# A change to a kernel

A Trainium2 kernel in Tile. Each change is traced through the code before it is run; then its result is given, and at the end why.

## The inputs

From the reference program:

~~~python
D_MODEL = 1024
BATCH = 1
SEQ = 1024
DEPTH = 1
DEC_BATCH = 1
DEC_SEQ = 2048
PAST_LEN = 128
GRID_W = 64
NA_HEADS = 8
NA_HEAD_DIM = 64
NA_WIDTH = NA_HEADS * NA_HEAD_DIM
WIN_R = 8
WIN_C = 16
Q_BLOCK_C = 16
K_BLOCK_C = 32
DN_HEADS = 4
DN_HEAD_DIM = 128
DN_WIDTH = DN_HEADS * DN_HEAD_DIM
CONV_K = 5
CHUNK = 64
N_DIR = 2
EPS = 1e-6
PROJ_SIZES = (3 * NA_WIDTH, NA_WIDTH, 3 * DN_WIDTH, DN_WIDTH, N_DIR * DN_HEADS, N_DIR * DN_HEADS, D_MODEL, D_MODEL)
D_IN = 3 * NA_WIDTH + NA_WIDTH + 3 * DN_WIDTH + DN_WIDTH + 2 * N_DIR * DN_HEADS + 2 * D_MODEL
kernel_name = "hybrid_natten_gdn_encoder"
_drawn_inputs = setup_inputs
def setup_inputs(seed: int = 0) -> dict:
    key = jax.random.key(seed)
    ks = jax.random.split(key, 14)
    nrm = jax.random.normal
    x_prompt = nrm(ks[0], (BATCH, SEQ, D_MODEL), jnp.float32)
    x_sample = nrm(ks[1], (DEC_BATCH, DEC_SEQ, D_MODEL), jnp.float32)
    norm_g = 1.0 + 0.02 * nrm(ks[2], (DEPTH, D_MODEL), jnp.float32)
    w_in = nrm(ks[3], (DEPTH, D_MODEL, D_IN), jnp.float32) * D_MODEL ** -0.5
    attn_q_norm_g = 1.0 + 0.02 * nrm(ks[4], (DEPTH, NA_HEAD_DIM), jnp.float32)
    attn_k_norm_g = 1.0 + 0.02 * nrm(ks[5], (DEPTH, NA_HEAD_DIM), jnp.float32)
    attn_rpb = 0.02 * nrm(ks[6], (DEPTH, NA_HEADS, 2 * WIN_R - 1, 2 * WIN_C - 1), jnp.float32)
    dn_conv_w = nrm(ks[7], (DEPTH, CONV_K, 3 * DN_WIDTH), jnp.float32) * CONV_K ** -0.5
    dn_a_log = jnp.log(jax.random.uniform(ks[8], (DEPTH, N_DIR, DN_HEADS), jnp.float32, minval=1.0, maxval=16.0))
    dt = jnp.exp(jax.random.uniform(ks[9], (DEPTH, N_DIR, DN_HEADS), jnp.float32,
                                    minval=math.log(1e-3), maxval=math.log(1e-1)))
    dn_dt_bias = dt + jnp.log(-jnp.expm1(-dt))
    dn_norm_g = 1.0 + 0.02 * nrm(ks[10], (DEPTH, DN_HEAD_DIM), jnp.float32)
    w_branch_a = nrm(ks[11], (DEPTH, NA_WIDTH, D_MODEL), jnp.float32) * NA_WIDTH ** -0.5
    w_branch_b = nrm(ks[12], (DEPTH, DN_WIDTH, D_MODEL), jnp.float32) * DN_WIDTH ** -0.5
    w_out = nrm(ks[13], (DEPTH, D_MODEL, D_MODEL), jnp.float32) * D_MODEL ** -0.5
    return {"x_prompt": x_prompt, "x_sample": x_sample, "norm_g": norm_g, "w_in": w_in,
            "attn_q_norm_g": attn_q_norm_g, "attn_k_norm_g": attn_k_norm_g, "attn_rpb": attn_rpb,
            "dn_conv_w": dn_conv_w, "dn_a_log": dn_a_log, "dn_dt_bias": dn_dt_bias, "dn_norm_g": dn_norm_g,
            "w_branch_a": w_branch_a, "w_branch_b": w_branch_b, "w_out": w_out}
def setup_inputs(seed=0):
    import zlib
    import numpy as np
    out = dict(_drawn_inputs(seed))
    spreads = {}
    factors = {'norm_g': 5.43,
     'attn_q_norm_g': 8.0,
     'attn_k_norm_g': 8.0,
     'attn_rpb': 112.337,
     'dn_norm_g': 23.926}
    for name, (base, spread) in spreads.items():
        noise = np.random.default_rng([zlib.crc32(name.encode()), seed]).standard_normal(out[name].shape)
        drawn = base * np.exp(spread * noise) if base else spread * noise
        out[name] = __import__('jax').numpy.asarray(drawn.astype(out[name].dtype))
    for name, factor in factors.items():
        out[name] = (out[name] * factor).astype(out[name].dtype)
    return out
~~~

## The kernel

This version passes the check below. Parts that the changes do not touch are left out, as marked.

~~~python
from contextlib import ExitStack
import numpy as np
import concourse.bass as bass
import concourse.tile as tile
from concourse import bass_isa, mybir
F32 = mybir.dt.float32
F16 = mybir.dt.float16
BF16 = mybir.dt.bfloat16
I32 = mybir.dt.int32
AF = mybir.ActivationFunctionType
ALU = mybir.AluOpType
AX = mybir.AxisListType
PSUM = bass.MemoryType.PSUM
DRAM = bass.MemoryType.DRAM
MUL, ADD, SUB, MAX, MIN = ALU.mult, ALU.add, ALU.subtract, ALU.max, ALU.min
D = 1024
# ... lines 17 to 19 left out
BLK = 512
NB = 6
# ... lines 22 to 34 left out
def emit(nc, tc, x_prompt, x_sample, norm_g, w_in, attn_q_norm_g, attn_k_norm_g, attn_rpb, dn_conv_w, dn_a_log,
         dn_dt_bias, dn_norm_g, w_branch_a, w_branch_b, w_out, cst, y_prompt, y_sample):
    class Pinned:
        def __init__(self, eng, on=False):
# ... lines 39 to 41 left out
        def __getattr__(self, name):
            f = getattr(self.eng, name)
            def call(*a, **k):
# ... lines 45 to 52 left out
                if self.on:
                    if self.last is not None:
                        tc.add_manual_dep(i.ins, self.last.ins.name,
# ... lines 56 to 60 left out
    V, S, G, T, SY = (Pinned(e) for e in (nc.vector, nc.scalar, nc.gpsimd, nc.tensor, nc.sync))
    win = w_in[0]
    def pool(name, bufs=1, side=None, space=None):
        kw = {}
        if space is not None:
            kw["space"] = space
        if side is not None:
            kw["side"] = side
        p = tc.tile_pool(name=name, bufs=bufs, **kw)
        return p, p.__enter__()
    def close(p):
        p.__exit__(None, None, None)
# ... lines 73 to 85 left out
    def allmax(sm, m2, m, ps):
        n = m.shape[1]
        for a in range(0, n, ps[2]):
            c = min(ps[2], n - a)
            pm = ps[0].tile([128, ps[2], 128], F32, name="pm", tag=ps[1])
# ... lines 91 to 96 left out
        S.activation(hi, st, AF.Identity, scale=s)
        V.scalar_tensor_tensor(lo, in0=st, scalar=s, in1=hi, op0=MUL, op1=SUB)
    def gemm(ps, whi, wlo, hh, hl, kt=8, c0=0, c1=128, t0=0, t1=512):
# ... lines 100 to 103 left out
    HB = BLK // 2
    hdr = [dr.tile([128, 2, 2, 8, HB], F16, name=f"hdr{b}") for b in range(NB)]
    obd = [dr.tile([512, BLK], F32, name=f"obd{b}") for b in range(NB)]
    zad = [dr.tile([512, BLK], F32, name=f"zad{b}") for b in range(NB)]
    szd = [dr.tile([512, BLK], F32, name=f"szd{b}") for b in range(NB)]
    gtd = [dr.tile([16, 128, HB], F32, name=f"gtd{i}") for i in range(2 * NB)]
# ... lines 110 to 122 left out
    def deltanet():
        SLOTS, UNITS, MOST, FIRST, LAST = 7, 34.0, 3000, (0, 4), (3, 5)
        sm = opn("sm", bufs=4)
        dcp = opn("dcp")
        wdp = opn("wdp", bufs=8)
        slot = opn("slot", bufs=SLOTS)
        wk = opn("wk", bufs=2)
# ... lines 130 to 135 left out
        sn = 0
        later, mids, ends_ = {}, [], []
        gens = {c: [] for c in "SOIFHW"}
        def at(n, f, *a):
            later.setdefault(sn + n, []).append((f, a))
# ... lines 141 to 146 left out
        def advance(cs, most=None):
# ... lines 148 to 192 left out
        tiles = [t for p in range(5) for s in streams for t in s[p:p + 1]]
# ... lines 194 to 227 left out
        def load_x(g):
            xt = slot.tile([128, D], F32, name="xt", tag="IT")
# ... lines 230 to 259 left out
        def rows():
            def group(g):
                if x2:
                    xt, rs = x2.pop(0)
                else:
                    xt = load_x(g)
# ... lines 266 to 277 left out
        def rows_h():
            for n in range(1, 12):
# ... lines 280 to 283 left out
                for i in range(2):
                    while not ahead:
                        yield
                    g, xt = ahead.pop(0)
# ... lines 288 to 295 left out
        def factors(a, b, ts):
            n = b - a
            m3 = sm.tile([128, 3, 8], F32, name="wma", bufs=2)
            m, m2, p = (m3[:, i] for i in range(3))
# ... lines 300 to 302 left out
            for c in range(0, n, 4):
                pm = ps_tr.tile([128, 4, 128], F32, name="pm", tag="tr")
# ... lines 305 to 333 left out
            st = wk.tile([128, n, src.shape[1]], F32, name="wst", tag="xt", bufs=2)
# ... lines 335 to 358 left out
            t.st = slot.tile([128, 8, 128], F32, name="wst", tag=tag)
# ... lines 360 to 410 left out
        def weights(k):
# ... lines 412 to 418 left out
            for p in range(1, 5):
# ... lines 420 to 432 left out
                if p < 4:
                    for s in streams[4:]:
                        for _ in range(2):
                            if extra:
                                i, src = extra.pop(0)
# ... lines 438 to 452 left out
            m2 = sm.tile([128, 2], F32, name="am2", bufs=1)
# ... lines 454 to 456 left out
            m2 = sm.tile([128, 3], F32, name="am3", bufs=1)
# ... lines 458 to 460 left out
            for j, c in enumerate((QA, KA, VA)):
# ... lines 462 to 464 left out
                sts = [staged(win[:, c:c + 128], i) for i in range(2)]
# ... lines 466 to 476 left out
                t = ps_mm.tile([128, 2, HB], F32, name="pp", tag="mm")
# ... lines 478 to 500 left out
        def evacuate(t, n, pp):
# ... lines 502 to 511 left out
            th = wk.tile([128, HB], F32, name="thz", bufs=3)
# ... lines 513 to 524 left out
        def raw_tables(n, hj):
            pb = halfbank()[:, 0:32].rearrange("p (a b) -> p a b", a=2)
            for c in range(2):
                cs = slice(128 * c, 128 * c + 128)
# ... lines 529 to 538 left out
        def products():
            work, nxt, tabled = [], 0, 0
            while work or nxt < 60:
# ... lines 542 to 569 left out
                else:
                    t = x[0]
                    pp = halfbank()
# ... lines 573 to 585 left out
        def tables(u):
            be, al = ba[:, :, 0:8], ba[:, :, 8:16]
            def tl(name, bufs=3):
                return wk.tile([128, 8, 8], F32, name=name, bufs=bufs)
# ... lines 590 to 629 left out
            pr = ps_tr.tile([128, 128], F32, name="pr", tag="tr")
# ... lines 631 to 642 left out
        class Conv:
# ... lines 644 to 655 left out
            def silu(self):
                th = self.rv(0)
# ... lines 658 to 660 left out
        def operands(h, b):
# ... lines 662 to 679 left out
            done = lambda i: end(convdone.add, (6 * h + b, i))
# ... lines 681 to 785 left out
        def inverse(h, it):
# ... lines 787 to 789 left out
            X = wk.tile([128, 1056], F32, name="X", bufs=1)
            U = wk.tile([128, 1024], F32, name="YT", bufs=1)
            W = wk.tile([128, 704], F32, name="Yo", bufs=1)
            Xr, Ur = (t[:, 0:1024].rearrange("p (r k) -> p r k", r=32) for t in (X, U))
            for par in range(2):
                q = 64 * par
                SY.dma_start(X[q:q + 32, 0:1024], ed[0].rearrange("c b r k -> (c b) (r k)"))
# ... lines 797 to 801 left out
            V.memset(X[:, 0:1024:33], 1.0)
# ... lines 803 to 813 left out
            Xb = X.rearrange("p (b r) -> p b r", b=4)
            def mulsum(out, x, y, n):
                t = tmp[:, 0:n[0] * n[1] * n[2]].rearrange("p (a b c) -> p a b c", a=n[0], b=n[1])
                V.tensor_tensor(t, x, y, op=MUL)
                V.tensor_reduce(out, t, axis=AX.X, op=ADD)
# ... lines 819 to 823 left out
            for h2 in range(2):
                S.activation(A16[:, 8 * h2:8 * h2 + 8, 8 * h2:8 * h2 + 8], GD[:, h2], AF.Copy)
                for q in range(2):
                    ps, cs = slice(64 * q, 64 * q + 64), slice(8 + 4 * h2, 12 + 4 * h2)
                    S.activation(Y[ps, cs, 16 + 8 * h2:24 + 8 * h2], GD[ps, 2 + h2, q::2, :], AF.Copy)
# ... lines 829 to 841 left out
            for n, (c0, nc_, nk) in enumerate(((0, 4, 8), (4, 2, 16), (6, 2, 16))):
# ... lines 843 to 846 left out
            for n, (c0, nc_, i0) in enumerate(((0, 8, 8), (0, 4, 0), (4, 4, 0))):
# ... lines 848 to 858 left out
            RR = wk.tile([128, 2, 512], F32, name="RR", tag="X", bufs=1)
# ... lines 860 to 864 left out
            parts = []
            for order in ((0, 0), (1, 1)), ((0, 1), (1, 0)):
                l = []
                for bi, d in order:
# ... lines 869 to 875 left out
                    l.append(u)
                parts.append(l)
            for l in parts:
# ... lines 879 to 925 left out
            for l in parts:
                Z = wk.tile([128, 4, 32], F32, name="Z", bufs=1)
# ... lines 928 to 933 left out
                Z2 = wk.tile([128, 4, 64], F32, name="Z2", bufs=1)
# ... lines 935 to 940 left out
        visits, live, chains = {}, set(), [0]
        SS = {}
        def chain(h, prompt, d):
            blocks = [4, 5] if prompt else [0, 1, 2, 3]
            if d:
                blocks.reverse()
            cs = [(b, c) for b in blocks for c in (range(4) if d == 0 else range(3, -1, -1))]
            e, key = 4 * d + h, (prompt, d)
            for n, (b, c) in enumerate(cs):
                while (h, b // 2) not in invdone:
# ... lines 951 to 954 left out
                P, IT = o.P[:, d], o.IT[:, d]
                first_chunk, last_chunk, first_visit = n == 0, n == len(cs) - 1, d == o.d0
                while not first_visit and not o.seen[o.d0] & 1 << c:
# ... lines 958 to 960 left out
                t = wk.tile([128, 128], F32, name="t", bufs=3)
                if not first_chunk:
# ... lines 963 to 965 left out
                    V.scalar_tensor_tensor(t, in0=pk[:, 0], scalar=col(tb.egc), in1=o.V[:, c, :], op0=MUL, op1=SUB)
# ... lines 967 to 970 left out
                if not last_chunk:
                    vn2 = wk.tile([128, 128], F32, name="vn2", bufs=3)
                    S.activation(vn2, pk[:, 0], AF.Identity, scale=col(tb.nbeg))
                vn = wk.tile([128, 128], F32, name="vn", bufs=3)
# ... lines 975 to 981 left out
                if first_chunk:
                    SS[key] = wk.tile([128, 128], F32, name=f"S{int(prompt)}{d}", bufs=1)
                    V.tensor_copy(SS[key], pk[:, 2])
                elif not last_chunk:
                    V.scalar_tensor_tensor(S0, in0=S0, scalar=col(tb.egl), in1=pk[:, 2], op0=MUL, op1=ADD)
                if not first_chunk and not first_visit:
                    V.scalar_tensor_tensor(M, in0=pk[:, 1], scalar=col(tb.egc), in1=M, op0=MUL, op1=ADD)
                if first_chunk and first_visit:
                    V.tensor_copy(M, pk[:, 3])
                else:
                    V.tensor_tensor(M, M, pk[:, 3], op=ADD)
# ... lines 993 to 997 left out
        def finish(o):
            M = o.P[:, o.d0]
            ss = sm.tile([128, 4], F32, name="ssf", bufs=2)
# ... lines 1001 to 1004 left out
            a = sm.tile([128, 4], F32, name="af", bufs=4)
            G.tensor_tensor(a, ss, o.rq, op=MUL)
            G.tensor_tensor(a, a, o.rq, op=MUL)
            G.tensor_scalar(a, a, 1.0 / 128, EPS, op0=MUL, op1=ADD)
# ... lines 1009 to 1020 left out
            SY.dma_start(obd[o.b][128 * o.h:128 * o.h + 128, :], ot)
# ... lines 1022 to 1026 left out
        def launch():
            l = todo["half"]
            if l and rel.get(l[0] - 2, sn) < sn:
                n = l.pop(0)
# ... lines 1031 to 1033 left out
                at(2, halves.__setitem__, n, t)
            l = todo["op"]
            if l and len(live) < SLOTS and len(gens["H"]) + len(ahead) + len(live) < 6 + (len(rel) > 11) and opstage[0] and nraw.get(l[0], 0) == (6 if l[0][1] in LAST else 9) and \
# ... lines 1037 to 1039 left out
                go("O", operands(*l.pop(0)))
            l = todo["inv"]
            if l and not invbusy[0] and opdone.get((l[0][0], 2 * l[0][1] + 1), sn) < sn:
                invbusy[0] = True
                go("I", inverse(*l.pop(0)))
            l = todo["sc"]
            if n_bias and len(rel) > 24:
                go("W", bias_table())
                n_bias.clear()
            if l and chains[0] < 3 and (l[0][0], 2 if l[0][1] else l[0][2]) in invdone:
                chains[0] += 1
                go("S", chain(*l.pop(0)))
# ... lines 1052 to 1062 left out
        V.tensor_reduce(gm, grow, axis=AX.X, op=MAX, apply_absolute_value=True)
        pow2(gm, pg, gs, 0)
        rs = [rms(xt) for xt in xs]
# ... lines 1066 to 1069 left out
        next(f)
        next(f)
# ... lines 1072 to 1075 left out
        pts.append(transposed(xs[1], t0[0], 128))
        low_part(pts[1], *t0, 128)
        sg = small()
        next(sg)
# ... lines 1080 to 1082 left out
        x2 = [(xt, rms(xt)) for xt in x2]
# ... lines 1084 to 1086 left out
        filler = products()
        prologue.clear()
        def rest():
# ... lines 1090 to 1097 left out
            next(sg, 0)
# ... lines 1099 to 1106 left out
        while 59 not in rel or any(todo.values()) or any(gens.values()) or later:
            step_slot()
        for e in (T, V, S, G, SY):
            e.pin(False)
        while stk:
            close(stk.pop())
    deltanet()
    oad = [dr.tile([512, BLK], F32, name=f"oad{b}") for b in range(NB)]
# ... lines 1115 to 1126 stand in the diff
    NPS = [2, 2, 2, 1]
# ... lines 1128 to 1135 stand in the diff
        G.memset(bt, NEG)
        for ri in range(8):
            if rt == 0:
                rs = max(ri - 4, 0)
                k0, dr0 = rs, rs - ri + 7
            elif rt == 1:
                k0, dr0 = ri, 3
            else:
                k0 = min(ri, 4)
                dr0 = k0 - 4 - ri + 7
            src = ud.rearrange("(t i) r k -> i t (r k)", t=3)[:, :, 32 * (15 * h + dr0):32 * (15 * h + dr0 + 8)]
            SY.dma_start(bt[16 * ri:16 * ri + 16, :, 32 * k0:32 * k0 + 256], src)
        return bt
    row0 = (0, 8, 16, 24, 32, 40)
    anchors = {}
    def pair(hp_):
        w = K()
        w.hp, w.rt, w.q, w.k, w.sq = hp_, None, {}, {}, []
        w.hi, w.lo = (nw.tile([128, 3, 8, 128], F16, name=f"w{n}", tag=f"w{n}") for n in ("hi", "lo"))
        w.vd = dr.tile([48, 64, 256], F16, name=f"vd{hp_}")
        w.p = [None] * 3
        return w
    def pair_scales(w, V):
        fs = []
        for j in range(3):
            fs.append(sm.tile([128, 1], F32, name=f"fn{j}", bufs=2))
            V.tensor_scalar(fs[j], w.p[j], pg, 2.0 ** -3, op0=MUL, op1=MUL)
        w.frow = sm.tile([128, 2, 4], F32, name="frow", bufs=2)
        for j in range(4):
            V.tensor_copy(w.frow[:, 1, j:j + 1], fs[j // 2])
        V.scalar_tensor_tensor(w.frow[:, 0, :], in0=w.frow[:, 1, :], scalar=1.0 / 64, in1=w.frow[:, 1, :], op0=MUL, op1=MUL)
        w.fo = sm.tile([128, 1], F32, name="fo", bufs=3)
# ... lines 1168 to 1174 stand in the diff
                at(1, "dve", biggest, st)
            else:
                at(1, "act", high, st, s)
        def biggest(st):
            m = sm.tile([128, 1], F32, name="wm")
            VP.tensor_reduce(m, st.rearrange("p k c -> p (k c)"), axis=AX.X, op=MAX, apply_absolute_value=True)
            at(0, "pe", spread, st, m)
        def spread(st, m):
            pm = ps_Q.tile([128, 128], F32, name="pm", tag="Q")
            TP.transpose(pm, m.to_broadcast([128, 128]), ident)
            at(0, "dve2", scale, st, pm)
        def scale(st, pm):
            m2 = sm.tile([128, 1], F32, name="wm2")
            VP.tensor_reduce(m2, pm, axis=AX.X, op=MAX)
            ps = sm.tile([128, 2], F32, name="wps", bufs=8)
            pow2(m2, ps[:, 0:1], ps[:, 1:2], 14, VP)
            done(ps[:, 0:1])
            at(1, "act", high, st, ps[:, 1:2])
        def high(st, s):
            SP.activation(hi, st, AF.Identity, scale=s)
            at(0, "dve2", low, st, s)
        def low(st, s):
            VP.scalar_tensor_tensor(lo, in0=st, scalar=s, in1=hi, op0=MUL, op1=SUB)
        at(n, "dma", load)
    def next_pair(w):
        def done(j):
            def f(p):
                w.p[j] = p
                if j == 2:
                    pair_scales(w, VP)
            return f
        for j, c in enumerate((QA, KA, VA)):
            load_weights(XS[j], win[:, c + 128 * w.hp:c + 128 * w.hp + 128], w.hi[:, j], w.lo[:, j], done(j))
    TP, VP, SP = Pinned(T, PIN & 1), Pinned(V, PIN & 2), Pinned(S, PIN & 4)
    def proj_mm(w, b, t):
        hh, hl = H[b]
        ts = slice(128 * t, 128 * t + 128)
        pp = ps_mm.tile([128, 384], F32, name="ppn", tag="mm")
        for k in range(8):
            TP.matmul(pp, hh[:, k, ts], w.hi[:, :, k, :], start=(k == 0), stop=False)
            yield
            TP.matmul(pp, hh[:, k, ts], w.lo[:, :, k, :], start=False, stop=False)
            yield
            TP.matmul(pp, hl[:, k, ts], w.hi[:, :, k, :], start=False, stop=(k == 7))
# ... lines 1219 to 1229 stand in the diff
            ss = sm.tile([128, 4], F32, name="ssn")
            VP.tensor_reduce(ss, sq, axis=AX.X, op=ADD)
            G.tensor_tensor(ss, ss, w.frow[:, 0, :], op=MUL)
            G.tensor_scalar(ss, ss, 1.0, EPS, op0=MUL, op1=ADD)
            rpow(ss, ss, mhalf, 4)
            G.tensor_tensor(ss, ss, w.frow[:, 1, :], op=MUL)
            r0 = row0[b] + 2 * t
            anchors[b] = anchors["last"] = SY.dma_start(w.vd[r0:r0 + 2].rearrange("r c e -> (r c) e"), vt.rearrange("p a b -> p (a b)"))
            scale(ss)
        def scale(ss):
            G.tensor_tensor(sq, qs[:, 0:256].rearrange("p (a b) -> p a b", a=4),
                            ss[:, :, None].to_broadcast([128, 4, 64]), op=MUL)
            w.sq.append(sq.rearrange("p a b -> p (a b)"))
            if t % 2:
                at(1, "pe", proj_tr, w, b, t // 2)
        at(0, "dve1", norm)
    def proj_tr(w, b, t2):
        pt = ps_Q.tile([128, 2, 256], F32, name="pqk", tag="Q")
        for j in range(2):
            x = w.sq.pop(0)
            TP.transpose(pt[:, 0].rearrange("p (b r c) -> p r b c", b=4, r=4)[:, 2 * j:2 * j + 2], x[:, 0:128], ident)
            TP.transpose(pt[:, 1, 128 * j:128 * j + 128], x[:, 128:256], ident)
        if t2 == 0:
            w.q[b] = tuple(nk.tile([128, BLK], F16, name=n, bufs=5) for n in ("qh", "ql"))
        sq = 0 if b < 4 else 1
        if sq not in w.k:
            w.k[sq] = tuple(nk.tile([128, (2048, 1024)[sq]], F16, name=f"{n}{sq}", bufs=(1, 2)[sq]) for n in ("kh", "kl"))
        qh, ql = w.q[b]
        kh, kl = w.k[sq]
        qv = lambda t: t.rearrange("p (b r) -> p b r", b=4)[:, :, 64 * t2:64 * t2 + 64]
        pq_ = pt[:, 0].rearrange("p (b r) -> p b r", b=4)
        bs = slice(BLK * (b - 4 * sq) + 256 * t2, BLK * (b - 4 * sq) + 256 * t2 + 256)
# ... lines 1262 to 1264 left out
        def low():
            VP.scalar_tensor_tensor(qv(ql), in0=pq_, scalar=gg, in1=qv(qh), op0=MUL, op1=SUB)
            VP.tensor_tensor(kl[:, bs], pt[:, 1], kh[:, bs], op=SUB)
            nonlocal done
            done += 1
        at(0, "act2", high)
        at(0, "dve2", low)
# ... lines 1272 to 1276 left out
    def unit_scores(u):
# ... lines 1278 to 1282 left out
        if cb == 0:
            w.Os = wk.tile([128, 4, 128], F32, name="Os")
# ... lines 1285 to 1287 left out
        pS = [ps_S.tile([128, 512], F32, name="pS", tag="S") for _ in range(2)]
        for n, (a, c) in enumerate(((0, 0), (0, 1), (1, 0))):
            for hd in range(2):
                hs = slice(64 * hd, 64 * hd + 64)
                TP.matmul(pS[hd][:, 0:N], qg[a][hs, 128 * cb:128 * cb + 128],
                          kg[c][hs, u.kr - rows0:u.kr - rows0 + u.nr, u.kc:u.kc + 32], start=(n == 0), stop=(n == 2))
        u.Sb = [wk.tile([128, 512], F32, name="Sb", bufs=SBB) for _ in range(2)]
        mx = sm.tile([128, 2], F32, name="mx")
        for hd in range(2):
            VP.tensor_tensor_reduce(out=u.Sb[hd][:, 0:N], in0=pS[hd][:, 0:N], in1=w.bts[hd][:, (0, 1, 1, 2)[cb], :], scale=1.0,
                                    scalar=-3e38, op0=ADD, op1=MAX, accum_out=mx[:, hd:hd + 1])
        u.nm = sm.tile([128, 2], F32, name="nm")
        VP.tensor_tensor(u.nm, mx, npq.to_broadcast([128, 2]), op=MUL)
    def unit_exp(u):
        N = 32 * u.nr
        u.sme = sm.tile([128, 2], F32, name="sme", bufs=4)
# ... lines 1304 to 1306 left out
    def unit_transpose(u, hd):
        w, N = u.w, 32 * u.nr
        if hd == 0:
            u.vw = wk.tile([128, 4, 256], F16, name="vw")
            for j in range(u.nr // 4):
                SY.dma_start(u.vw[:, j, :], w.vd[u.kr + 4 * j:u.kr + 4 * j + 4, u.kc:u.kc + 32, :])
            u.ph = [wk.tile([128, 512], F16, name="ph", bufs=PHB) for _ in range(2)]
            u.pl = [wk.tile([128, 512], F16, name="pl", bufs=PHB) for _ in range(2)]
            u.pT = [None, None]
        u.pT[hd] = pT = ps_T.tile([128, 512], F32, name="pT", tag="T")
        for j in range(u.nr // 4):
            TP.transpose(pT[:, 128 * j:128 * j + 128], u.Sb[hd][:, 128 * j:128 * j + 128], ident)
        SP.activation(u.ph[hd][:, 0:N], pT[:, 0:N], AF.Copy)
    def unit_low(u, hd):
        N = 32 * u.nr
        VP.tensor_tensor(u.pl[hd][:, 0:N], u.pT[hd][:, 0:N], u.ph[hd][:, 0:N], op=SUB)
        if hd:
            u.rs = sm.tile([128, 2], F32, name="rsn")
            VP.reciprocal(u.rs, u.sme)
    def unit_values(u):
        u.po = po = ps_O.tile([128, 2, 2, 64], F32, name="pon", tag="o")
        nch = u.nr // 4
        for hd in range(2):
            for j in range(nch):
                js = slice(128 * j, 128 * j + 128)
                vv = u.vw[:, j, :].rearrange("p (a h e) -> p a h e", a=2, h=2)[:, :, hd, :]
                TP.matmul(po[:, hd], u.ph[hd][:, js], vv, start=(j == 0), stop=False)
                TP.matmul(po[:, hd, 0], u.pl[hd][:, js], vv[:, 0], start=False, stop=(j == nch - 1))
    def unit_out(u):
        os = u.Os[:, u.cb].rearrange("p (h e) -> p h e", h=2)
        for hd in range(2):
            SP.activation(os[:, hd], u.po[:, hd, 1], AF.Identity, scale=u.rs[:, hd:hd + 1])
    def unit_sum(u):
        os = u.Os[:, u.cb].rearrange("p (h e) -> p h e", h=2)
# ... lines 1341 to 1347 stand in the diff
        ot = wk.tile([128, BLK], F32, name="otn", bufs=OTB)
        SY.dma_start(ot, dst(zad))
        def gate():
            VP.scalar_tensor_tensor(ot, in0=pO, scalar=u.w.fo, in1=ot, op0=MUL, op1=MUL)
            SY.dma_start(dst(oad), ot)
        at(0, "dve2", gate)
    def branch_weights(n):
        for e in range(8):
            if e % 2 == 0:
                y = h1.tile([128, 2, 2, 2, 4, 128], F16, name=f"y{e}", tag="h", bufs=4)
# ... lines 1358 to 1364 left out
    for b in (4, 5, 0, 1, 2, 3):
        H[b] = [(h1 if b > 3 else hr).tile([128, 8, BLK], F16, name=f"r{n}{b}", tag="h", bufs=4 if b > 3 else 8)
# ... lines 1367 to 1372 left out
    for i, t in enumerate((w.hi, w.lo)):
        SY.dma_start(t.rearrange("p j k c -> p (j k c)"), wt0[:, 3072 * i:3072 * i + 3072])
    w.p = [abp[:, 4 + j:5 + j] for j in range(3)]
    pair_scales(w, V)
    load_H(4)
    load_H(5)
    order = [8, 9, 0, 1, 2, 3, 4, 5, 6, 7, 10, 11]
    L11, L12, L22, S1, S2, S3, S4 = range(7)
    R11, R21, R22, T1, T3, T4, T2 = range(7)
# ... lines 1382 to 1403 stand in the diff
            pow2(m2, c.pp, s, 14, VP)
            for j in range(2):
                SP.activation(c.o[j][0], x[:, j], AF.Identity, scale=s)
            yield
            for j in range(2):
                VP.scalar_tensor_tensor(c.o[j][1], in0=x[:, j], scalar=s, in1=c.o[j][0], op0=MUL, op1=SUB)
            yield
        c.steps = steps()
        return c
    def parts(hi, lo, src, s):
        SP.activation(hi, src, AF.Identity, scale=s)
        VP.scalar_tensor_tensor(lo, in0=src, scalar=s, in1=hi, op0=MUL, op1=SUB)
# ... lines 1416 to 1465 stand in the diff
            ps = ps_o.tile([128, 512], F32, name="po_", tag="o")
            for p in range(4):
                (mh, ml), (wh, wl) = c.m[p], wo[p]
                TP.matmul(ps, mh[:, l], wh[:, r], start=p == 0, stop=False)
                TP.matmul(ps, mh[:, l], wl[:, r], start=False, stop=False)
                TP.matmul(ps, ml[:, l], wh[:, r], start=False, stop=p == 3)
            return ps
        def plus(x, ps):
            VP.scalar_tensor_tensor(x, in0=ps, scalar=fo, in1=x, op0=MUL, op1=ADD)
# ... lines 1475 to 1481 stand in the diff
        plus(u, product(S2, T2))
        add(x12, u)
        yield
        plus(u, product(S3, T3))
        add(x22, u)
        add(x21, u)
        yield
# ... lines 1489 to 1491 left out
        yield
        plus(x11, product(L12, R21))
        yield
        plus(x12, product(S4, R22))
        SY.dma_start(ys[rows[0], :], xt[0].rearrange("p a b -> p (a b)"))
        yield
        plus(x21, product(L22, T4))
# ... lines 1499 to 1510 stand in the diff
        later.setdefault((sn + n, eng), []).append((f, a))
    def run(eng):
        for f, a in later.pop((sn, eng), ()):
            f(*a)
    def work(n, mm):
        for _ in range(n):
            next(mm, None)
    def slot(mm):
        nonlocal sn
        run("dma")
        if units and units[0][0] <= sn:
            unit_bias(units[0][1])
        work(PW[0], mm)
        out = None
        if C:
            out = C.pop(0)
            unit_values(out)
            unit_out(out)
        work(PW[1], mm)
        run("act")
        run("dve")
        t = B.pop(0)[1] if B and B[0][0] <= sn else None
        if out:
            unit_sum(out)
        for hd in range(2):
# ... lines 1536 to 1538 left out
            work(PW[2 + hd], mm)
        if t:
            C.append(t)
        run("dve1")
        post()
        for u in E:
            unit_exp(u)
        E.clear()
# ... lines 1547 to 1549 left out
        work(PW[4], mm)
        if units and units[0][0] <= sn:
            u = units.pop(0)[1]
            unit_scores(u)
            E.append(u)
            B.append((sn + 2, u))
        run("act2")
        run("dve2")
        post()
# ... lines 1559 to 1564 stand in the diff
        if hp_ < 3:
            nxt = pair(hp_ + 1)
            next_pair(nxt)
# ... lines 1568 to 1573 stand in the diff
                work(1, mm)
            if hp_ == 0 and b in (4, 5, 0, 1):
                with tc.issue_after(anchors[b].ins):
                    load_H((2, 3, None, None, 0, 1)[b])
            for a in ats:
                for cb in range(4):
# ... lines 1580 to 1598 stand in the diff
        close(stk.pop())
    pw = opn("pw")
# ... lines 1601 to 1607 stand in the diff
    so4 = sm.tile([128, 1], F32, name="so4", bufs=1)
# ... lines 1609 to 1621 stand in the diff
            hi, lo = (w[:, :, 256 * (i % 2):256 * (i % 2) + 256] for w in wo[i // 2])
            parts(hi[:, 0:3], lo[:, 0:3], st[:, 1:4], so4)
            G.tensor_tensor(st[:, 0], st[:, 0], st[:, 1], op=SUB)
            G.tensor_tensor(st[:, 3], st[:, 3], st[:, 0], op=SUB)
            G.tensor_tensor(st[:, 2], st[:, 2], st[:, 3], op=SUB)
# ... lines 1627 to 1646 stand in the diff
        if n < 11:
            run_merged(merged(cs_[n + 1], wkm if n % 2 == 0 else nwm), ow)
        for _ in ow:
            pass
        if n < 10:
            cs_.append(chunk(order[n + 2]))
        ps = cs_[n + 2].steps if n < 10 else iter(())
# ... lines 1654 to 1665 stand in the diff
    close(p_cp)
    close(p_dr)
_INS = ["x_prompt", "x_sample", "norm_g", "w_in", "attn_q_norm_g", "attn_k_norm_g", "attn_rpb", "dn_conv_w", "dn_a_log",
        "dn_dt_bias", "dn_norm_g", "w_branch_a", "w_branch_b", "w_out"]
_OUTS = [("y_prompt", (1, 1024, 1024)), ("y_sample", (1, 2048, 1024))]
def kernel(**inputs):
    import concourse.bacc as bacc
# ... lines 1673 to 1676 left out
    aps = {n[3:]: nc.dram_tensor(n, a.shape, mybir.dt.from_np(a.dtype), kind="ExternalInput").ap()
           for n, a in arrays.items()}
    for n, shape in _OUTS:
        aps[n] = nc.dram_tensor(f"out_{n}", shape, F32, kind="ExternalOutput").ap()
# ... lines 1681 to 1683 left out
    return tuple(r.results[0][f"out_{n}"] for n, _ in _OUTS)
~~~

## The check

Each version is built for the chip and then run in the instruction-level simulator with its race detector on. The run must end, and the outputs must be finite and agree with the reference within bounds. A version can fail by a data race, a semaphore race, a deadlock, NaN or inf, wrong values, a read of memory that it has not written, or a refusal by the build. The simulator fills memory that was never written with NaN and refuses most reads of bytes that still belong to an earlier tile. Tile gives a tile its slot at its first write; tiles of one tag take their slots in the order in which the code first writes them, while other ready work may be reordered; a deadlock over slots is found when the kernel is built.

## Change 1, to the kernel above

~~~diff
--- before.py
+++ after.py
@@ -1115,12 +1115,15 @@
     TB = 256
     PIN, LA, SBB, PHB, SQB, QSB, OTB = 7, 2, 4, 2, 3, 2, 1
     PW = [3, 4, 4, 3, 3, 7]
+    PT = [2, 3, 3, 2, 2, 4]
     BTB = 3
     XB = 3
     XS = [5, 9, 13]
+    p_pc, pcn = pool("pcn", side="right")
     p_nw, nw = pool("nw", side="right", bufs=2)
     p_h1, h1 = pool("h1", side="right")
     p_hr, hr = pool("hr", side="right")
+    p_ne, ne = pool("ne", side="right", bufs=2)
     nk = opn("nk", bufs=2)
     wk = opn("nwk", bufs=2)
     sm = opn("nsm", bufs=4)
@@ -1128,8 +1131,8 @@
     ps_S = opn("n_S", bufs=NPS[1], space=PSUM)
     ps_T = opn("n_T", bufs=NPS[2], space=PSUM)
     ps_O = opn("n_O", bufs=NPS[3], space=PSUM)
+    p_Q, ps_Q = pool("n_Q", bufs=1, side="right", space=PSUM)
     p_mm, ps_mm = pool("n_mm", bufs=NPS[0], side="right", space=PSUM)
-    p_Q, ps_Q = pool("n_Q", bufs=1, side="right", space=PSUM)
     def bias_tile(h, rt):
         nr = 16 if rt == 1 else 12
         bt = wk.tile([128, 3, nr * 32], F32, name="bt", tag="bt", bufs=BTB)
@@ -1168,7 +1171,7 @@
         V.tensor_tensor(w.fo, fs[2], zf[:, 4 + w.hp:5 + w.hp], op=MUL)
     def load_weights(n, src, hi, lo, done, s=None):
         def load():
-            st = wk.tile([128, src.shape[0] // 128, src.shape[1]], F32, name="wst", tag="xt", bufs=XB)
+            st = ne.tile([128, src.shape[0] // 128, src.shape[1]], F32, name="wst", tag="xt", bufs=XB)
             with tc.issue_after(anchors["last"].ins):
                 SY.dma_start(st, src.rearrange("(k p) c -> p k c", p=128))
             if s is None:
@@ -1219,11 +1222,11 @@
             yield
         at(0, "act", proj_parts, w, b, t, pp)
     def proj_parts(w, b, t, pp):
-        qs = wk.tile([128, 384], F32, name="qs", bufs=QSB)
+        qs = ne.tile([128, 384], F32, name="qs", bufs=QSB)
         SP.activation(qs, pp, AF.Copy, scale=2.0 ** -20)
-        sq = wk.tile([128, 4, 64], F32, name="sqn", bufs=SQB)
+        sq = ne.tile([128, 4, 64], F32, name="sqn", bufs=SQB)
         SP.activation(sq.rearrange("p a b -> p (a b)"), qs[:, 0:256], AF.Square)
-        vt = wk.tile([128, 2, 128], F16, name="vt")
+        vt = ne.tile([128, 2, 128], F16, name="vt")
         SP.activation(vt[:, 0], qs[:, 256:384], AF.Copy)
         G.tensor_tensor(vt[:, 1], qs[:, 256:384], vt[:, 0], op=SUB)
         def norm():
@@ -1341,7 +1344,7 @@
         for hd in range(2):
             VP.scalar_tensor_tensor(os[:, hd], in0=u.po[:, hd, 0], scalar=u.rs[:, hd:hd + 1], in1=os[:, hd], op0=MUL, op1=ADD)
     def block_out(u):
-        pO = ps_Q.tile([128, BLK], F32, name="pO", tag="Q") if p_g is None else ps_O.tile([128, BLK], F32, name="pO", tag="o")
+        pO = ps_Q.tile([128, BLK], F32, name="pO", tag="Q")
         for cb in range(4):
             TP.transpose(pO.rearrange("p (r c) -> p r c", c=64)[:, :, 16 * cb:16 * cb + 16], u.Os[:, cb], ident)
         dst = lambda d: d[u.b][128 * u.w.hp:128 * u.w.hp + 128, :]
@@ -1382,22 +1385,24 @@
     def chunk(i):
         c = K()
         c.i, cs = i, slice(TB * (i % 2), TB * (i % 2) + TB)
-        c.th = [pr.tile([128, 8, TB], F32, name="th", bufs=4) for j in range(2)]
-        c.pp = pr.tile([128, 1], F32, name="opp", bufs=4)
-        op = pr.tile([128, 2, 2, 4, TB], F16, name="op", bufs=2)
-        c.o = [(op[:, j, 0], op[:, j, 1]) for j in range(2)]
+        c.pp = pcn.tile([128, 1], F32, name="opp", bufs=4)
+        def big(name, *shape):
+            return hr.tile([128, *shape], F16 if name == "op" else F32, name=name, tag="h", bufs=8)
         def steps():
-            x = pr.tile([128, 3, 4, TB], F32, name="x", bufs=1)
-            for t, d in enumerate((oad, obd, szd)):
-                SY.dma_start(x[:, t], d[i // 2].rearrange("(k p) t -> p k t", p=128)[:, :, cs])
-            for j in range(2):
-                SY.dma_start(c.th[j], gtd[i].rearrange("(e j) p t -> j p e t", j=2)[j])
-            G.tensor_tensor(x[:, 1], x[:, 1], x[:, 2], op=MUL)
-            yield
-            m, m2, s = (pr.tile([128, 1], F32, name=n, bufs=2) for n in ("om", "om2", "osp"))
-            VP.tensor_reduce(m, x[:, 0:2].rearrange("p a k t -> p (a k t)"), axis=AX.X, op=MAX, apply_absolute_value=True)
-            yield
-            pm = ps_g.tile([128, 128], F32, name="pm", tag="g")
+            x, z = big("x", 2, 4, TB), big("z", 4, TB)
+            c.th = [big(f"th{h}", 4, 2, TB) for h in range(2)]
+            op = big("op", 2, 2, 4, TB)
+            c.o = [(op[:, j, 0], op[:, j, 1]) for j in range(2)]
+            for t, d in ((x[:, 0], oad), (x[:, 1], obd), (z, szd)):
+                SY.dma_start(t, d[i // 2].rearrange("(k p) t -> p k t", p=128)[:, :, cs])
+            for h in range(2):
+                SY.dma_start(c.th[h].rearrange("p e j t -> p (e j) t"), gtd[i][8 * h:8 * h + 8].rearrange("e p t -> p e t"))
+            G.tensor_tensor(x[:, 1], x[:, 1], z, op=MUL)
+            yield
+            m, m2, s = (pcn.tile([128, 1], F32, name=n, bufs=2) for n in ("om", "om2", "osp"))
+            VP.tensor_reduce(m, x.rearrange("p a k t -> p (a k t)"), axis=AX.X, op=MAX, apply_absolute_value=True)
+            yield
+            pm = ps_Q.tile([128, 128], F32, name="pm", tag="Q")
             TP.transpose(pm, m.to_broadcast([128, 128]), ident)
             yield
             VP.tensor_reduce(m2, pm, axis=AX.X, op=MAX)
@@ -1416,50 +1421,51 @@
     def merged(c, m):
         c.m = []
         for p in range(4):
-            us = [c.th[j][:, 2 * p:2 * p + 2] for j in range(2)]
+            th = c.th[p // 2][:, 2 * (p % 2):2 * (p % 2) + 2]
             for e in range(2):
+                y = ps_g.tile([128, 2, TB], F32, name="py_", tag="g")
                 for j in range(2):
-                    y = ps_g.tile([128, TB], F32, name="py_", tag="g")
                     (wh, wl), (oh, ol) = wy[2 * p + e, j], c.o[j]
                     for k in range(4):
-                        TP.matmul(y, wh[:, k], oh[:, k], start=(k == 0), stop=False)
+                        TP.matmul(y[:, j], wh[:, k], oh[:, k], start=(k == 0), stop=False)
                         yield
-                        TP.matmul(y, wh[:, k], ol[:, k], start=False, stop=False)
+                        TP.matmul(y[:, j], wh[:, k], ol[:, k], start=False, stop=False)
                         yield
-                        TP.matmul(y, wl[:, k], oh[:, k], start=False, stop=(k == 3))
+                        TP.matmul(y[:, j], wl[:, k], oh[:, k], start=False, stop=(k == 3))
                         yield
-                    posts.append((gated, us[j][:, e], y))
+                posts.append((gated, th[:, e], y))
+            posts.append((blocks, c, m, p, th[:, :, 0], th[:, :, 1]))
+    posts, due, splits = [], [], []
+    def gated(th, y):
+        VP.scalar_tensor_tensor(th, in0=th, scalar=1.0, in1=y, op0=ADD, op1=MUL)
+    def blocks(c, m, p, u, v):
+        G.tensor_tensor(u, u, v, op=ADD)
+        l, q = (x.rearrange("p a (b t) -> p a b t", b=2) for x in (u, v))
+        G.tensor_tensor(q[:, 0, 0], l[:, 0, 1], l[:, 1, 1], op=ADD)
+        G.tensor_tensor(q[:, 1, 0], l[:, 0, 0], l[:, 0, 1], op=SUB)
+        G.tensor_tensor(q[:, 0, 1], q[:, 0, 0], l[:, 0, 0], op=SUB)
+        G.tensor_tensor(q[:, 1, 1], l[:, 1, 0], q[:, 0, 1], op=SUB)
+        splits.append((c, m, p, l, q))
+    def post():
+        for f, *x in due:
+            f(*x)
+        due[:] = posts
+        posts.clear()
+    def split():
+        while splits:
+            c, m, p, l, q = splits.pop(0)
             t = m(p)
             c.m.append((t[:, 0], t[:, 1]))
-            posts.append((blocks, t, *us))
-    posts, splits = [], []
-    def gated(th, y):
-        VP.scalar_tensor_tensor(th, in0=th, scalar=1.0, in1=y, op0=ADD, op1=MUL)
-    def blocks(t, u, v):
-        G.tensor_tensor(u, u, v, op=ADD)
-        l = u.rearrange("p a (b t) -> p a b t", b=2)
-        q = v.rearrange("p a (b t) -> p (a b) t", b=2)
-        G.tensor_tensor(q[:, 0], l[:, 0, 1], l[:, 1, 1], op=ADD)
-        G.tensor_tensor(q[:, 2], l[:, 0, 0], l[:, 0, 1], op=SUB)
-        G.tensor_tensor(q[:, 1], q[:, 0], l[:, 0, 0], op=SUB)
-        G.tensor_tensor(q[:, 3], l[:, 1, 0], q[:, 1], op=SUB)
-        splits.append((t, l, q))
-    def post():
-        while len(posts) > 1:
-            f, *x = posts.pop(0)
-            f(*x)
-    def split():
-        if splits:
-            t, l, q = splits.pop(0)
             for d, x in ((slice(0, 2), l[:, :, 0]), (slice(2, 3), l[:, 1:2, 1]), (slice(3, 7), q)):
-                parts(t[:, 0, d], t[:, 1, d], x, 2.0 ** -28)
+                x_ = t[:, :, d] if len(x.shape) == 3 else t[:, :, d].rearrange("p i (a b) t -> p i a b t", a=2)
+                parts(x_[:, 0], x_[:, 1], x, 2.0 ** -28)
     def output(c):
         i = c.i
         xs, ys, t0 = (x_sample[0], y_sample[0], TB * i) if i < 8 else (x_prompt[0], y_prompt[0], TB * (i - 8))
         rows = [slice(t0 + 128 * t, t0 + 128 * t + 128) for t in range(2)]
-        fo = sm.tile([128, 1], F32, name="ofo")
+        fo = pcn.tile([128, 1], F32, name="ofo", bufs=2)
         VP.tensor_tensor(fo, c.pp, fab, op=MUL)
-        xt = [wk.tile([128, 2, 512], F32, name="xo", tag="xt", bufs=XB) for t in range(2)]
+        xt = [ws.tile([128, 2, 512], F32, name="xo", tag="st", bufs=4) for t in range(2)]
         for t in range(2):
             SY.dma_start(xt[t].rearrange("p a b -> p (a b)"), xs[rows[t], :])
         def product(l, r):
@@ -1475,7 +1481,7 @@
         def add(x, u):
             G.tensor_tensor(x, x, u, op=ADD)
         x11, x12, x21, x22 = (xt[t][:, n] for t in range(2) for n in range(2))
-        u = pr.tile([128, 512], F32, name="u", bufs=2)
+        u = ws.tile([128, 2, 512], F32, name="u", tag="st", bufs=4)[:, 0]
         SP.activation(u, product(L11, R11), AF.Identity, scale=fo)
         add(x11, u)
         yield
@@ -1499,12 +1505,18 @@
         SY.dma_start(ys[rows[1], :], xt[1].rearrange("p a b -> p (a b)"))
         yield
     def early():
-        nonlocal ps_g, p_g, pr, p_pr
-        for p in (p_Q, p_mm, p_hr):
-            close(p)
-        p_pr, pr = pool("pr", side="right")
-        p_g, ps_g = pool("p_g", bufs=3, side="right", space=PSUM)
-    ps_g = p_g = pr = p_pr = None
+        nonlocal ws, p_ws
+        close(p_ne)
+        p_ws, ws = pool("ws", side="right")
+        sts.extend(load_out(i) for i in range(4))
+    def load_out(i):
+        p, n = divmod(i, 2)
+        st = ws.tile([128, 4, 256], F32, name="wst", tag="st", bufs=4)
+        for j, (k, c) in enumerate(((0, 1), (0, 0), (1, 0), (1, 1))):
+            SY.dma_start(st[:, j], w_out[0][256 * p + 128 * k:256 * p + 128 * k + 128, 512 * c + 256 * n:512 * c + 256 * n + 256])
+        return st
+    ws = p_ws = None
+    sts = []
     units, B, C, E, sn, done = [], [], [], [], 0, 0
     later = {}
     def at(n, eng, f, *a):
@@ -1559,6 +1571,16 @@
         split()
         work(PW[5], mm)
         sn += 1
+    cs_ = []
+    nwm = lambda p: nw.tile([128, 2, 7, 128], F16, name="mm", tag=("whi", "wlo")[p % 2], bufs=2)
+    wkm = lambda p: wk.tile([128, 2, 7, 128], F16, name="mm", bufs=4)
+    def begin(i, ns):
+        cs_.append(chunk(i))
+        def load():
+            with tc.issue_after(anchors["last"].ins):
+                next(cs_[-1].steps)
+        for n, e, f in zip(ns, ("dma", "dve2", "pe", "dve2", "dve2"), (load, *[next] * 4)):
+            at(n, e, f, *() if f is load else (cs_[-1].steps,))
     for hp_ in range(4):
         if hp_:
             w = nxt
@@ -1568,6 +1590,8 @@
         for b, ats in ((4, ()), (5, (4,)), (0, ()), (1, (0,)), (2, (1,)), (3, (2, 3, 5))):
             if hp_ == 3 and b == 0:
                 branch_weights(0)
+            if hp_ == 3 and b == 3:
+                begin(order[0], (0, 2, 3, 3, 4))
             for t in range(4):
                 mm = proj_mm(w, b, t)
                 slot(mm)
@@ -1580,19 +1604,17 @@
                     u = K()
                     u.w, u.b, u.cb = w, a, cb
                     units.append((sn + LA, u))
-    cs_, filler = [], iter(())
-    nwm = lambda p: nw.tile([128, 2, 7, 128], F16, name="mm", tag=("whi", "wlo")[p % 2], bufs=2)
-    wkm = lambda p: wk.tile([128, 2, 7, 128], F16, name="mm", bufs=4)
+    close(p_mm)
+    p_g, ps_g = pool("p_g", bufs=2, side="right", space=PSUM)
+    begin(order[1], (1, 3, 4, 4, 5))
+    filler = iter(())
+    n = 0
+    PW = PT
     while units or B or C or later:
-        if p_g is None and done == 48:
+        if ws is None and done == 48:
             early()
-            for i in order[:2]:
-                cs_.append(chunk(i))
-                n = 4 * len(cs_) - 4
-                for d, e in ((0, "dma"), (2, "dve2"), (3, "pe"), (3, "dve2"), (4, "dve2")):
-                    at(n + d, e, next, cs_[-1].steps)
-            start = sn + 5
-        if cs_ and sn == start:
+        n += 1
+        if n == 2:
             filler = merged(cs_[0], nwm)
         slot(filler)
     while stk:
@@ -1601,7 +1623,6 @@
     wk = opn("pwk", bufs=2)
     sm = opn("psm", bufs=4)
     ps_o = opn("p_o", bufs=5, space=PSUM)
-    XB = 4
     fab = sm.tile([128, 1], F32, name="fab", bufs=1)
     VP.tensor_tensor(fab, pab, po_, op=MUL)
     VP.tensor_scalar_mul(fab, fab, 2.0 ** (-1 + 28 + 2 - 42))
@@ -1609,13 +1630,6 @@
     VP.tensor_scalar_mul(so4, so_, 0.25)
     wo = [[pw.tile([128, 7, 512], F16, name=f"wo{n}{p}") for n in "hl"] for p in range(4)]
     def out_weights():
-        def load(i):
-            p, n = divmod(i, 2)
-            st = wk.tile([128, 4, 256], F32, name="wst", tag="xt", bufs=XB)
-            for j, (k, c) in enumerate(((0, 1), (0, 0), (1, 0), (1, 1))):
-                SY.dma_start(st[:, j], w_out[0][256 * p + 128 * k:256 * p + 128 * k + 128, 512 * c + 256 * n:512 * c + 256 * n + 256])
-            return st
-        sts = [load(i) for i in range(XB)]
         old = None
         for i in range(8):
             st = sts[i]
@@ -1627,20 +1641,19 @@
             G.tensor_tensor(st[:, 1], st[:, 3], st[:, 1], op=SUB)
             if old:
                 parts(*old, so4)
-            if i + XB - 1 < 8 and i:
-                sts.append(load(i + XB - 1))
+                if len(sts) < 8:
+                    sts.append(load_out(len(sts)))
             old = hi[:, 3:7], lo[:, 3:7], st
             yield
         parts(*old, so4)
         yield
     def run_merged(g, other=iter(())):
-        for n, _ in enumerate(g):
-            if n % 12 == 11:
+        for n, _ in enumerate(g, 1):
+            if n % 24 == 0:
                 post()
-            if n % 48 == 35:
+                next(other, None)
+            if n % 48 == 36:
                 split()
-            if n % 24 == 23:
-                next(other, None)
     ow = out_weights()
     run_merged(filler, ow)
     for n in range(12):
@@ -1654,12 +1667,10 @@
         for k, _ in enumerate(output(cs_[n])):
             post()
             if k == 1:
-                posts.append((lambda: None,))
-                post()
                 split()
             if k in (0, 1, 3, 4, 5):
                 next(ps, None)
-    for p in (p_g, p_pr, p_h1, p_nw):
+    for p in (p_g, p_Q, p_ws, p_hr, p_h1, p_nw, p_pc):
         close(p)
     while stk:
         close(stk.pop())
~~~

### Trace

1. Hunks in order.
 - Pools: new `PT`; right-side SBUF pools `pcn` (outermost) and `ne` (innermost). `n_Q` now opens before `n_mm`.
 - `wst`, `qs`, `sqn` and `vt` move from `wk` to `ne`. `pO` always takes tag "Q".
 - `chunk`: `x`, `z`, `th0`, `th1` and `op` take tag "h" of `hr` (8 slots); the [128,1] tiles go to `pcn`; `pm` uses `ps_Q`.
 - `merged`: one [128,2,256] bank per `e`; `post` lags by one call; `split` allocates the output tile.
 - `output`: `fo` moves to `pcn`; `xo` and `u` go to `ws`, tag "st".
 - `early` only swaps `ne` for `ws` and loads four `w_out` pieces.
 - New `begin`: chunk `order[0]` starts in the last pair at `b == 3`, `order[1]` after the pair loop. `p_mm` closes there and `p_g` (2 banks) opens.
 - Tail: `out_weights`, `run_merged` and the closing order.

2. PSUM total. `NPS = [2, 2, 2, 1]` plus `n_Q` gives 2+2+2+1+1 = 8 banks. Closing `p_mm` (the top of the right side) and opening two for `p_g` gives 8 again. Later `p_o` takes 5 where S, T and O (5) were: 5+1+2 = 8. It fits. The right side of SBUF nests pcn, nw, h1, hr, ws, and the last loop closes them in reverse.

3. Slots of tag "h" in `hr`. An H tile is 8·512·2 = 8192 bytes; `x`, `th` and `op` are 8192 each and `z` is 4096. H[0], H[1] and H[2] have had their last projection by `b == 3`, so six slots can come free. Chunk 0 needs five. Chunk 1 takes the sixth, the two of H[3], and then those of chunk 0's `x` and `z`. Chunk 2 begins after chunk 1's matmuls, and 3+5 = 8. No cycle.

4. Gate layout. `gtd[i]` rows are (e j). `c.th[h]` holds rows 8h to 8h+7 as e local, j. For p = 3: `th[1][:, 2:4]` is global e = 6, 7, equal to the old `2 * p:2 * p + 2`. In `blocks`, the old q indices 0, 2, 1, 3 become (0,0), (1,0), (0,1), (1,1), and `"p i (a b) t -> p i a b t"` restores that order in `split`. The values match.

5. Accumulation in `y`. The second half's `start` clears the has_written bits of the whole bank. The Trainium skill's PSUM page says such a clear leaves the data alone. By then the group of `y[:, 0]` has issued its stop, and TensorE matmuls complete in order. Safe.

6. `p_g` with two banks. In `run_merged`, the third `y` starts at n = 49 and `gated` of the first is emitted at n = 72. That DVE operation needs only matmuls 1 to 24, and the DVE work before it (`parts`) needs no PE result. The wait resolves. In slots, 16 matmuls each and posts at 10 and 12 put the first `gated` at 28, before 49.

7. Last `pp`. `PW` sums to 24, so `slot` reaches the 24th yield and `work(1, mm)` then queues `proj_parts` under the incremented `sn`. For the last projection that read is traced after `close(p_mm)`. `n == 2` keeps the first `y` write one slot behind it. Whether the builder accepts a read traced after its pool closes is not shown in the printed lines; nothing is rested on it.

8. DRAM reads of chunk 0, a moved read. `order[0]` is 8, so `steps` reads `oad[4]`, all 512 rows. Rows 384 to 511 are pair 3's, written only by `SY.dma_start(dst(oad), ot)` in `gate`. Is that write traced before the new load? The slot numbers decide.
 - A pair takes 24 slots in b order 4, 5, 0, 1, 2, 3; units pop one a slot, no sooner than 2 slots after being queued.
 - Pair 0: block 4 is queued at sn = 8 and scored in 10–13; block 0 in 18–21; block 1 in 22–25; blocks 2, 3, 5, queued at 24, in 26–37.
 - Pair 1: block 4 is queued at 32 behind those twelve and scored in 38–41. Then block 0 in 42–45, block 1 in 46–49, the last twelve in 50–61.
 - Pair 2: block 4 in 62–65, and the last twelve in 74–85.
 - Pair 3 starts at 72: block 4 is queued at 80 and scored in 86–89.

9. Following the last unit (cb = 3, scored in slot 89). `B.append((sn + 2, u))` gives 91. Slot 91 pops it into `t`, transposes, and does `C.append(t)`. That slot's `C.pop(0)` came earlier, so `unit_values`, `unit_out` and `unit_sum` for it run in slot 92. `block_out` needs `u.Os` from all four cb, so `gate` and its `oad[4]` store are traced in slot 92 at the earliest, at or after its `dve2` phase. The call line is left out, but it cannot precede `unit_out`.

10. The load. `if hp_ == 3 and b == 3: begin(order[0], (0, 2, 3, 3, 4))` runs before slot 72+20 = 92, and `at(0, "dma", load)` keys it to slot 92. `slot` opens with `run("dma")`, before `C.pop(0)`. So the read of `oad[4]` is traced before pair 3's store of rows 384–511. Tile derives dependences from trace order, which makes the later store wait for the read, not the reverse. `tc.issue_after(anchors["last"].ins)` orders the load after a `w.vd` store, which is no `oad` write. Before the change, the same load waited for `done == 48`, after slot 96.

11. What is read. `oad[4]` is a fresh DRAM tile, and no earlier printed line writes its rows 384–511. These are k = 3 of `"(k p) t -> p k t"`, landing in `x[:, 0, 3]`. `VP.tensor_reduce(m, x...)` then takes the maximum over them. No schedule can put the store first. Chunk `order[1]` = 9 loads at sn = 97, after that store: clean.

12. Remaining places. The `sts` refill is traced after the earlier readers of tag "st"; `ofo` has 2 slots for one chunk at a time. The branch weights' load slots are left out, so whether any falls after `close(p_ne)` stays open.

13. Weighing. Step 10 is certain on every schedule; step 7 is only possible. The expected failure is a read of never-written DRAM rows of `oad[4]`. If the simulator lets the load through, the same bytes appear as NaN in the reduction, so E is the near alternative.

Verdict before the run: it reads memory that it has not written, or goes out of bounds (chance of passing: 7 in 100).

### Result

The version deadlocked.

~~~text
DeadlockException: Deadlock detected!
Tile otn_33331 (needed by I-33332, InstDMACopy from kernel.py::45) is waiting for a slot of tag 'otn' (without tag= or offset=, a tile's tag is its name) of pool 'nwk' (bufs=1); all of that tag's slots are held by otn_32953.
Tile bt_33471 (needed by I-33472, InstMemset from kernel.py::45) is waiting for a slot of tag 'bt' (without tag= or offset=, a tile's tag is its name) of pool 'nwk' (bufs=3); all of that tag's slots are held by bt_32645, bt_32655, bt_33461.
Tile vw_33012 (needed by I-33013, InstDMACopy from kernel.py::45) is waiting for a slot of tag 'vw' (without tag= or offset=, a tile's tag is its name) of pool 'nwk' (bufs=2); all of that tag's slots are held by vw_32799, vw_32912.
Tile pqk_32841 (needed by I-32842, InstMatmult from kernel.py::45) is waiting for a slot of tag 'Q' of pool 'n_Q' (bufs=1); all of that tag's slots are held by pm_32839.
If the tiles on a line above must be live at the same time, raise bufs= for their tag or give some of them another tag.
  line 1692, in kernel: with tile.TileContext(nc) as tc:
~~~

## Trying a fix

The wait behind the rest is `pqk_32841` on `pm_32839`, n_Q's only slot. `begin` at sn 92 puts `pe` at 95. `proj_tr` takes every odd slot up to 97, so `pqk` follows `pm` there. Pinned TensorE then holds `unit_scores` behind `pqk`; pinned VectorE holds `pm`'s `dve2` reader behind those scores' reduction. The cycle stops later `otn`, `vw` and `bt`. The new `ns` tuples caused it. Chunk 1's `pe`, at 96+4=100, likely meets `pO`: `block_out` falls in slots 92, 96, 100, ... on that count. Step 10's early `oad[4]` load stands too. One repair is to give each `pm` its own slot and put chunk 0's load after slot 92. Reducing in phase `dve`, before `pe`, permits load 93 and `pm` 94; chunk 1 gets 101.

~~~diff
--- before.py
+++ after.py
@@ -1580,5 +1580,5 @@
             with tc.issue_after(anchors["last"].ins):
                 next(cs_[-1].steps)
-        for n, e, f in zip(ns, ("dma", "dve2", "pe", "dve2", "dve2"), (load, *[next] * 4)):
+        for n, e, f in zip(ns, ("dma", "dve", "pe", "dve2", "dve2"), (load, *[next] * 4)):
             at(n, e, f, *() if f is load else (cs_[-1].steps,))
     for hp_ in range(4):
@@ -1592,5 +1592,5 @@
                 branch_weights(0)
             if hp_ == 3 and b == 3:
-                begin(order[0], (0, 2, 3, 3, 4))
+                begin(order[0], (1, 2, 2, 2, 3))
             for t in range(4):
                 mm = proj_mm(w, b, t)
@@ -1607,5 +1607,5 @@
     close(p_mm)
     p_g, ps_g = pool("p_g", bufs=2, side="right", space=PSUM)
-    begin(order[1], (1, 3, 4, 4, 5))
+    begin(order[1], (1, 4, 5, 5, 6))
     filler = iter(())
     n = 0
~~~

Slots 94 and 101 hold neither `pqk` nor, by the count, `pO`, so each `pm` is read before the next tile of tag Q is written. The load in slot 93 is traced after the `oad[4]` store of slot 92. Chunk 0's operands are complete in slot 95, before `merged` starts in 97. Five tiles still fit the six free slots of `h`. Left-out branch weight phases and a second hidden fault in the tail remain the risks. Chance of passing: 77 in 100.

The patched version passed the check.

The run confirms the three edits together: the order exists, and the outputs pass in the simulator; the patched version was not run on a chip. The `ns` tuples alone did not cause the deadlock: chunk 0's (0, 2, 3, 3, 4) are the offsets of the old loop, and they collide because `pm` moved to tag "Q" while chunk 0's start moved into the pair loop. The patch cures the deadlock, and its later load of `oad[4]` also follows the store that it needs. It gives up one slot between chunk 0's load and its reduction, and chunk 1's operands come a slot later. The move from 100 to 101, placed by left-out calls, and the later `oad[4]` load were not tested alone.

## Why change 1 failed

The rule comes from the code's pinning and the message's `bufs=1`. With `PIN` = 7, `TP` and `VP` keep code order, so a tile of tag "Q" must have its last reader ahead of any `VP` operation that needs matmuls placed after the next "Q" tile. In the kernel before the change, `ps_g` held the chunks' `pm`, and `XS = [5, 9, 13]` put the weights' `pm` in even slots, `pqk` in odd ones.

Step 10's load follows a second rule: Tile takes dependences from trace order, so a DRAM read traced before the store of its rows never waits for that store. Before the change the start at `done == 48` kept the load behind it.

On a chip. The build stops while the instructions are being ordered, so no program exists and nothing reaches a chip.

The trace in hindsight. No step visited the hunk line `pm = ps_Q.tile([128, 128], F32, name="pm", tag="Q")` as a slot request. Step 2 counted the `n_Q` bank and stopped at "It fits"; it did not ask whether the users of that one bank can take it in turn. Steps 3 and 6 did test slot cycles, but only for "h" and "g". The printed numbers 92 + 3 and 93 + 2 both give 95, and `slot` prints `unit_scores` before `run("dve2")`. The line of `slot` that runs "pe" is left out; that it comes before `unit_scores` is inferred, while the message shows `pqk_32841` waiting on `pm_32839`.

Step 13 ranked the fault of step 10 first, yet a build that cannot order the instructions never reaches a read. That fault was never run by itself; in the patched version the load comes in slot 93, after the store traced in 92. The slot counts of steps 8 and 9 hold; carried on, they put block 1's scores in slots 94 to 97, and the scores of slot 95 are part of the cycle.

To carry over. When a tile moves into a one-slot PSUM tag used by pinned engines, list the step in which each user writes and frees it. Two users in one step deadlock if the first is freed by an operation queued behind work that needs matmuls placed after the second.
